# A change to a kernel

A Trainium2 kernel in Tile. Each change is traced through the code before it is run; then its result is given, and at the end why.

## The inputs

From the reference program:

~~~python
D_MODEL = 1024
BATCH = 1
SEQ = 256
DEPTH = 2
CTX_LEN = 256
GRID_W = 64
DA_HEADS = 6
DA_DIM = 32
DA_VDIM = 2 * DA_DIM
MLA_HEADS = 6
MLA_NOPE = 64
MLA_ROPE = 32
MLA_VDIM = 64
MLA_Q_RANK = 256
MLA_KV_RANK = 128
RET_HEADS = 4
RET_DIM = 64
RET_CHUNK = 128
DA_WIDTH = DA_HEADS * DA_VDIM
MLA_WIDTH = MLA_HEADS * MLA_VDIM
RET_WIDTH = RET_HEADS * RET_DIM
MIX_WIDTH = DA_WIDTH + MLA_WIDTH + RET_WIDTH
IN_SPLIT_SIZES = (DA_HEADS * 2 * DA_DIM, DA_HEADS * 2 * DA_DIM, DA_HEADS * DA_VDIM,
                  MLA_Q_RANK, MLA_KV_RANK, MLA_ROPE,
                  RET_WIDTH, RET_WIDTH, RET_WIDTH, RET_WIDTH)
IN_COLS = sum(IN_SPLIT_SIZES)
ATTN_ROT_DIM = 32
ROPE_BASE = 10000.0
Q_BLOCK = 128
N_EXPERTS = 16
N_GROUPS = 4
EXPERTS_PER_GROUP = N_EXPERTS // N_GROUPS
TOPK_GROUP = 1
TOP_K = 2
D_EXPERT = 512
ROUTED_SCALE = 1.0
N_MOD = 6
ALPHA = (2 * DEPTH) ** 0.25
BETA = (8 * DEPTH) ** -0.25
LN_EPS = 1e-5
RMS_EPS = 1e-6
~~~

The reference program's inputs, by name, type and shape:

~~~text
x: float32 [1, 256, 1024]
c: float32 [1, 1024]
ctx: float32 [1, 256, 1024]
c_ctx: float32 [1024]
w_ada: float32 [2, 1024, 6144]
b_ada: float32 [2, 6144]
w_in: float32 [2, 1024, 2592]
da_lambda: float32 [2, 4, 32]
da_subln: float32 [2, 64]
mla_q_norm: float32 [2, 256]
mla_w_uq: float32 [2, 256, 576]
mla_kv_norm: float32 [2, 128]
mla_w_ukv: float32 [2, 128, 768]
ret_decay_f: float32 [2, 4]
ret_decay_b: float32 [2, 4]
w_out: float32 [2, 1024, 1024]
ln1_g: float32 [2, 1024]
ln1_b: float32 [2, 1024]
router_w: float32 [1024, 16]
router_b: float32 [16]
exp_w1: float32 [2, 16, 1024, 512]
exp_w3: float32 [2, 16, 1024, 512]
exp_w2: float32 [2, 16, 512, 1024]
ln2_g: float32 [2, 1024]
ln2_b: float32 [2, 1024]
~~~

## The kernel

This version passes the check below. Parts that the changes do not touch are left out, as marked.

~~~python
import math
from contextlib import ExitStack
import numpy as np
import concourse.bass as bass
import concourse.tile as tile
from concourse import mybir
F32 = mybir.dt.float32
F32R = mybir.dt.float32r
BF = mybir.dt.bfloat16
I32 = mybir.dt.int32
AF = mybir.ActivationFunctionType
ALU = mybir.AluOpType
AX = mybir.AxisListType
# ... lines 14 to 17 left out
LN_EPS = 1e-5
# ... lines 19 to 89 left out
    slots = np.array([s for plan in PLANS for s in sum(plan, [])])
# ... lines 91 to 100 left out
        self.tiles = {}
# ... lines 102 to 104 left out
    def add_ring(self, pool, bufs, tag, limit, halves=False, most=None):
# ... lines 106 to 159 left out
def build(tc, x_in, ctx_in, wada, win, wout, wexp, wqkv, rw, prm_in, bro_in, lnr, cst_in, out, dbg=None):
# ... lines 161 to 163 left out
    V, A = Engine(nc.vector, load, "V"), Engine(nc.scalar, load, "A")
    G, T, S = nc.gpsimd, nc.tensor, nc.sync
# ... lines 166 to 179 left out
        for _, w in CHUNKS:
# ... lines 181 to 232 left out
    cp = es.enter_context(tc.tile_pool(name="cp", bufs=1))
    ring = es.enter_context(tc.tile_pool(name="ring", bufs=1))
    hlp = es.enter_context(tc.tile_pool(name="hlp", bufs=4))
# ... lines 236 to 254 left out
    ident = C("ident")
    eps_l = cp.tile([128, 1], F32, name="eps_l")
    V.memset(eps_l, LN_EPS)
    one = cp.tile([128, 1], F32, name="one")
    V.memset(one, 1.0)
    mean_of = cp.tile([128, 1], F32, name="mean_of")
    V.memset(mean_of, 1.0 / 1024)
    tab = cp.tile([128, 1], F32, name="tab")
# ... lines 263 to 265 left out
    def copy(out, in_, eng=None):
        if eng is None:
            n = int(np.prod(out.shape[1:]))
            eng = "A" if load["A"] + n / 1.2 + 170 < load["V"] + n / 0.96 + 70 else "V"
        if eng == "A":
            A.copy(out, in_)
        else:
            V.tensor_copy(out, in_)
    def level():
        load["A"] = load["V"] = 0.0
    def acc():
        return ps.tile([128, 512], F32, tag="acc", name="acc", bufs=2)
    def tpb():
        return ps.tile([128, 512], F32, tag="tp", name="tp", bufs=2)
    def sbig():
        return ps.tile([128, 1024], F32, tag="s", name="s", bufs=2)
# ... lines 282 to 288 left out
        T.matmul(o, lhsT=lh, rhs=rh, start=start, stop=False, skip_group_check=True)
        T.matmul(o, lhsT=lh, rhs=rl, start=False, stop=False, skip_group_check=True)
        T.matmul(o, lhsT=ll, rhs=rh, start=False, stop=stop, skip_group_check=True)
# ... lines 292 to 312 left out
        A.activation(t1, t1, AF.Exp, scale=-1.0)
        V.tensor_scalar_add(t2, t1, 1.0)
        A.activation(t3, t2, AF.Ln)
        V.tensor_scalar(ueq, t2, 1.0, None, op0=ALU.is_equal)
# ... lines 317 to 332 left out
    modT = [cp.tile([128, 6, 8, 2], F32, name=f"modT{l}") for l in range(2)]
# ... lines 334 to 374 left out
        tp = tpb()
# ... lines 376 to 395 left out
    def spread(dst, src, q0, scale=1.0):
# ... lines 397 to 411 left out
    class Norm:
        def __init__(self, pool, n, bufs=2):
            self.st = pool.tile([128, n, 2, 6], F32, tag="bst", name="bst", bufs=bufs)
            self.mv = pool.tile([128, n, 2], F32, tag="bmv", name="bmv", bufs=bufs)
# ... lines 416 to 419 left out
        def finish(self, shift):
            mv, rs = self.mv, self.rs
# ... lines 422 to 446 left out
            h = p.tile([128, 8, w], F32R, tag="A", name=nm + "H")
# ... lines 448 to 478 left out
    def attention(l, mx, at, hH, hL, mix):
# ... lines 480 to 482 left out
        tiles = range(NT)
# ... lines 484 to 556 left out
        kT = mx.tile([96, 6, 512], F32, tag="A", name="kT")
# ... lines 558 to 632 left out
        sums = at.tile([128, NT, 16], F32, name="sums")
# ... lines 634 to 636 left out
        def mean_square(b):
            sq = at.tile([128, 512], F32, tag="w5", name="sq", bufs=3)
# ... lines 639 to 684 left out
                KK = [hlp.tile([128, 2, 512], F32R, tag="wh", name="KK") for _ in range(2)]
# ... lines 686 to 710 left out
        def da(b, s):
# ... lines 712 to 714 left out
            for hd in range(2):
                row_ = 2 * b + hd
# ... lines 717 to 755 left out
        dx = hlp.tile([128, 2, 512], F32, tag="wh", name="dx")
# ... lines 757 to 766 left out
        for d_, (lp, lgx, tab, pc) in enumerate(((lpf, lgf, "cp1", "rp"), (lpb, lgb, "cm", "p"))):
            for p_ in range(2):
                A.activation(XI[:, d_, p_], C(tab), AF.Exp, scale=lp[:, p_:p_ + 1])
            A.activation(zeta[:, d_], lgx, AF.Exp, scale=C(pc))
            A.activation(cd[:, d_], lp, AF.Exp, scale=128.0)
# ... lines 772 to 774 left out
        for dst, src, c0 in ((rkT, zkv, 0), (rqT, zqg, 0), (gT, zqg, 256)):
            for p_ in range(2):
                tp = tpb()
                for i in tiles:
                    T.transpose(tp[:, 128 * i:128 * i + 128], src[:, i, c0 + 128 * p_:c0 + 128 * p_ + 128], ident)
                copy(dst[:, p_, :], tp[:, :W])
# ... lines 781 to 783 left out
        for d_ in range(2):
            for p_ in range(2):
                G.tensor_tensor(qx[d_][:, p_].rearrange("p (i t) -> p i t", t=128),
                                rqT[:, p_].rearrange("p (i t) -> p i t", t=128),
                                XI[:, d_, p_].unsqueeze(1).to_broadcast([128, NT, 128]), op=ALU.mult)
        U = at.tile([128, 6, 2, 128], F32, name="U", tag="U")
        jobs = [(0, 2), (0, 3), (1, 3), (1, 2), (0, 0), (1, 1)]
        for n, (d_, i) in enumerate(jobs):
            kz = at.tile([128, 4, 64], F32, tag="tok", name="kz", bufs=3)
            G.tensor_tensor(kz, zkv[:, i, 0:256].rearrange("p (h d) -> p h d", d=64),
                            zeta[:, d_, :].unsqueeze(2).to_broadcast([128, 4, 64]), op=ALU.mult)
            o = acc()
# ... lines 796 to 798 left out
            V.scalar_tensor_tensor(U[:, n], o[:, :256].rearrange("p (a b) -> p a b", a=2), 64.0,
                                   C("blk").unsqueeze(1).to_broadcast([128, 2, 128]), op0=ALU.mult, op1=ALU.mult)
# ... lines 801 to 803 left out
        for p_ in range(2):
            cf, cb_ = cd[:, 0, p_:p_ + 1], cd[:, 1, p_:p_ + 1]
            V.scalar_tensor_tensor(ST[:, 0, p_], U[:, 0, p_], cf, U[:, 1, p_], op0=ALU.mult, op1=ALU.add)
            V.scalar_tensor_tensor(ST[:, 1, p_], U[:, 2, p_], cb_, U[:, 3, p_], op0=ALU.mult, op1=ALU.add)
            V.scalar_tensor_tensor(ST[:, 2, p_], ST[:, 0, p_], cf, U[:, 4, p_], op0=ALU.mult, op1=ALU.add)
            V.scalar_tensor_tensor(ST[:, 3, p_], ST[:, 1, p_], cb_, U[:, 5, p_], op0=ALU.mult, op1=ALU.add)
# ... lines 810 to 812 left out
        for i in tiles:
# ... lines 814 to 816 left out
            o = sbig()
# ... lines 818 to 825 left out
        for p_ in range(2):
            o = acc()
            for i in tiles:
                oc = o[:, 128 * i:128 * i + 128]
                first = True
                for d_, st in ((0, sf), (1, sb_)):
                    if i in st:
                        T.matmul(oc, lhsT=st[i][:, p_], rhs=qx[d_][:, p_, 128 * i:128 * i + 128],
                                 start=first, stop=False, skip_group_check=True)
                        first = False
                for e in range(2):
                    T.matmul(oc[64 * e:64 * e + 64], lhsT=zkv[:, i, 256 + 128 * p_ + 64 * e:320 + 128 * p_ + 64 * e],
                             rhs=AR[i][:, 2 * e + p_], start=False, stop=True, skip_group_check=True)
            copy(mix[:, 6 + p_, :], o[:, :W])
            mean_square(6 + p_)
            G.tensor_tensor(mix[:, 6 + p_, :], mix[:, 6 + p_, :], gT[:, p_, :], op=ALU.mult)
            fill(1)
        sc_mla = 96 ** -0.5
        def mla(hp, s):
            nk = 512 if s == 0 else 256
            ATs = []
            for e in range(2):
                h = 2 * hp + e
                o = sbig()
# ... lines 850 to 860 left out
                for qt in range(2):
                    A.activation(P[:, qt, :nk], v[:, qt], AF.Exp, bias=mxv[:, qt:qt + 1], scale=sc_mla,
                                 accum_out=sums[:, 2 * s + qt, 10 + h:11 + h])
# ... lines 864 to 869 left out
        for hp in range(3):
# ... lines 871 to 876 left out
            else:
                V.reciprocal(Rr[:, :, 8 + 2 * hp:10 + 2 * hp], sums[:, :, 8 + 2 * hp:10 + 2 * hp])
# ... lines 879 to 884 left out
        V.reciprocal(Rr[:, :, 14:16], sums[:, :, 14:16])
# ... lines 886 to 888 left out
    def second_norm(l):
        xT, x2 = x1t["T"][:, 0], x1t["t"]
        for k in range(8):
            V.tensor_scalar(xT[:, k], xT[:, k], gains("ln2g", l)[:, k:k + 1], gains("ln2b", l)[:, k:k + 1], op0=ALU.mult,
                            op1=ALU.add)
        for i in range(2):
            for n in range(2):
                tp = tpb()
                for k in range(4):
                    T.transpose(tp[:, 128 * k:128 * k + 128], xT[:, 4 * n + k, 128 * i:128 * i + 128], ident)
                copy(x2[:, i, 512 * n:512 * n + 512], tp)
    mixer = Mix(0)
    at_stack = ExitStack()
    at = at_stack.enter_context(tc.tile_pool(name="at0", bufs=1, side="right"))
# ... lines 903 to 915 left out
    for l in range(DEPTH):
# ... lines 917 to 919 left out
        tiles = range(NT)
        ns = 1 if last else 2
        if l:
            at_stack = ExitStack()
            at = at_stack.enter_context(tc.tile_pool(name=f"at{l}", bufs=1, side="right"))
# ... lines 925 to 937 left out
        for b in by_time:
            copy(mH[:, b, :], mix[:, b, :])
# ... lines 940 to 946 left out
        lnp = lns.enter_context(tc.tile_pool(name=f"lnp{l}", bufs=1))
# ... lines 948 to 964 left out
        tp = tpb()
        for s in range(ns):
            for a in range(2):
                G.tensor_tensor(rws[:, s, :, 16 * a:16 * a + 16], rwt, rt_of[l][:, 1 + a, s].unsqueeze(2).to_broadcast([128, 8, 16]),
                                op=ALU.mult)
            for k in range(8):
                T.matmul(tp[:, 32 * s:32 * s + 32], lhsT=one.to_broadcast([128, 128]), rhs=rws[:, s, k],
                         start=(k == 0), stop=(k == 7), skip_group_check=True)
        V.tensor_copy(csum.rearrange("p s c -> p (s c)"), tp[:, :32 * ns])
        lgt = acc()
        lgs = lnp.tile([128, NT, 16], F32, name="lgs")
        rbs = ExitStack()
        for i in tiles:
            st = i // 2
            m2r, gpr, bpr = rowt[3 * st:3 * st + 3]
# ... lines 980 to 982 left out
            xT = lnp.tile([128, 8, 128], F32, tag="xT", name="xT", bufs=2)
            halves = [slice(512 * n, 512 * n + 512) for n in range(2)]
            os_ = []
            for n in range(2):
                o = acc() if n else sbig()[:, 0:512]
# ... lines 988 to 1007 left out
            for n, c in enumerate(halves):
                tn = lnp.tile([128, 512], F32, tag="tn", name="tn", bufs=3)
                V.tensor_mul(tn, os_[n], m2r[:, c])
                V.scalar_tensor_tensor(xn[:, c], xn[:, c], ALPHA, tn, op0=ALU.mult, op1=ALU.add)
                tp = tpb()
                for k in range(4):
                    T.transpose(tp[:, 128 * k:128 * k + 128], xn[:, 512 * n + 128 * k:512 * n + 128 * k + 128], ident)
                A.copy(xT[:, 4 * n:4 * n + 4, :], tp.rearrange("p (k t) -> p k t", t=128))
                for k in range(4 * n, 4 * n + 4):
                    T.matmul(lgt[:, 16 * i:16 * i + 16], lhsT=xT[:, k, :], rhs=rws[:, st, k, 0:16], start=(k == 0),
                             stop=(k == 7), skip_group_check=True)
                nrm.half(0, n, xn[:, c])
            mean, rs, shift = nrm.finish(True)[0]
            lg_ = lgs[:, i]
            V.scalar_tensor_tensor(lg_, csum[:, st, 0:16], mean, lgt[:, 16 * i:16 * i + 16], op0=ALU.mult, op1=ALU.subtract)
            V.tensor_scalar(lg_, lg_, rs, -1.0, op0=ALU.mult, op1=ALU.mult)
            V.tensor_tensor(lg_, lg_, csum[:, st, 16:32], op=ALU.add)
            if i == NT - 1:
                A.activation(tab, rs, AF.Sigmoid)
            A.activation(xn, xn, AF.Identity, bias=shift, scale=rs)
            for c, eng in zip(halves, (V, G)):
                eng.tensor_tensor(h2[:, c], xn[:, c], gpr[:, c], op=ALU.mult)
                eng.tensor_tensor(h2[:, c], h2[:, c], bpr[:, c], op=ALU.add)
# ... lines 1031 to 1035 left out
        def small(name, shape, dt=F32):
            return rp_.tile([128] + shape, dt, name=name)
        scr = small("scr", [NT, 16])
        A.activation(scr, lgs, AF.Sigmoid)
        if not last:
            xT = x1t["T"]
            ab = lnp.tile([128, 2, 8], F32, name="ab")
            for a, g in enumerate(("ln1g", "ln1b")):
                V.tensor_scalar_mul(ab[:, a], gains(g, l), ALPHA)
            for k in range(8):
                tp = tpb() if k % 2 else sbig()[:, 0:512]
                for i in tiles:
                    T.transpose(tp[:, 128 * i:128 * i + 128], x1[:, i, 128 * k:128 * k + 128], ident)
                A.activation(xT[:, :, k], tp.rearrange("p (s t) -> p s t", s=2), AF.Identity, bias=ab[:, 1, k:k + 1],
                             scale=ab[:, 0, k:k + 1])
# ... lines 1051 to 1054 left out
        V.tensor_tensor(cho, scr, B("rb")[:, None, :].to_broadcast([128, NT, 16]), op=ALU.add)
# ... lines 1056 to 1066 left out
        V.tensor_tensor(g2, g2, g3, op=ALU.max)
# ... lines 1068 to 1070 left out
        def first_max(v, desc, n, outm):
            V.reduce_max(r1, v, axis=AX.X)
            V.tensor_tensor(outm, v, r1.unsqueeze(2).to_broadcast([128, NT, n]), op=ALU.is_equal)
            V.tensor_tensor(outm, outm, desc[:, None, :].to_broadcast([128, NT, n]), op=ALU.mult)
            V.reduce_max(r1, outm, axis=AX.X)
            V.tensor_tensor(outm, outm, r1.unsqueeze(2).to_broadcast([128, NT, n]), op=ALU.is_equal)
# ... lines 1077 to 1080 left out
        gb = gm.rearrange("p i g -> p (i g)").unsqueeze(2).to_broadcast([128, NT * 4, 4])
        V.tensor_tensor(cmv, cho.rearrange("p i (g e) -> p (i g) e", e=4), gb, op=ALU.mult)
        gneg = small("gneg", [NT * 4])
        V.tensor_scalar(gneg, gm.rearrange("p i g -> p (i g)"), 1e30, -1e30, op0=ALU.mult, op1=ALU.add)
        V.tensor_tensor(cmv, cmv, gneg.unsqueeze(2).to_broadcast([128, NT * 4, 4]), op=ALU.add)
# ... lines 1086 to 1088 left out
        V.scalar_tensor_tensor(cm, o1, -2e30, cm, op0=ALU.mult, op1=ALU.add)
# ... lines 1090 to 1094 left out
        pp = acc()
        for i in tiles:
            T.matmul(pp[:, 16 * i:16 * i + 16], lhsT=tri_b, rhs=seb[:, i, :], start=True, stop=(i == 0),
                     skip_group_check=True)
            for j in range(i):
                T.matmul(pp[:, 16 * i:16 * i + 16], lhsT=ones_b, rhs=seb[:, j, :], start=False, stop=(j == i - 1),
                         skip_group_check=True)
        for j in tiles:
            T.matmul(pp[:, 16 * NT:16 * NT + 16], lhsT=ones_b, rhs=seb[:, j, :], start=(j == 0), stop=(j == NT - 1))
        per_expert = small("pos1", [NT, 16])
        V.scalar_tensor_tensor(per_expert, pp[:, :16 * NT].rearrange("p (i e) -> p i e", e=16), 1.0, se, op0=ALU.add,
# ... lines 1106 to 1108 left out
        def on_tiles(pos, p):
            n = pos.shape[2]
            def bc(name):
                return CL(name)[:, None, 0:n].to_broadcast([128, NT, n])
# ... lines 1113 to 1115 left out
            V.scalar_tensor_tensor(pos, p, -1.0, t, op0=ALU.add, op1=ALU.add)
# ... lines 1117 to 1119 left out
        V.scalar_tensor_tensor(key, pp[:, 16 * NT:16 * NT + 16], 16.0, C("keya"), op0=ALU.mult, op1=ALU.add)
# ... lines 1121 to 1124 left out
        V.tensor_tensor(s256, key.unsqueeze(1).to_broadcast(bc3), key.unsqueeze(2).to_broadcast(bc3), op=ALU.is_gt)
        V.reduce_sum(rank, s256, axis=AX.X)
        V.tensor_tensor(slot_of, rank.unsqueeze(1).to_broadcast(bc3), CL("srank").unsqueeze(2).to_broadcast(bc3),
                        op=ALU.is_equal)
        def by_slot(dst, src):
            V.tensor_tensor(s256, slot_of, src.unsqueeze(1).to_broadcast(bc3), op=ALU.mult)
            V.reduce_sum(dst, s256, axis=AX.X)
# ... lines 1132 to 1135 left out
        _, regs = nc.values_load_multi_w_load_instructions(
            eidi[0:1, 0:16], engines=[mybir.EngineType.SP], min_val=0, max_val=NE - 1,
            skip_runtime_bounds_check_because="the numbers of the sixteen experts")
        slot_expert.update({(l, s): r for s, r in enumerate(regs)})
# ... lines 1140 to 1144 left out
        for i in tiles:
# ... lines 1146 to 1148 left out
        ex = exs.enter_context(tc.tile_pool(name=f"ex{l}", bufs=1))
# ... lines 1150 to 1152 left out
        def gates_of():
            V.tensor_mul(gt, scr, se)
            den = small("den", [NT])
            V.reduce_sum(den, gt, axis=AX.X)
            V.reciprocal(den, den)
            V.tensor_tensor(gt, gt, den.unsqueeze(2).to_broadcast([128, NT, 16]), op=ALU.mult)
        def tiles_beyond():
            nxf = small("nxf", [1])
            V.reduce_sum(nxf, VX.rearrange("p m e -> p (m e)"), axis=AX.X)
            nxi = small("nxi", [1], I32)
            V.tensor_copy(nxi, nxf)
            return nc.values_load(nxi[0:1, 0:1], min_val=0, max_val=16 * NM,
                                  skip_runtime_bounds_check_because="at most so many tiles for each expert")
        def next_beyond():
# ... lines 1167 to 1170 left out
            V.reduce_max(xr, wxf, axis=AX.X)
# ... lines 1172 to 1174 left out
            V.reduce_sum(eo, wx.rearrange("p m e -> p e m"), axis=AX.X)
            xs_ = small("xs", [16])
            xb = small("xb", [1])
            V.reduce_sum(xs_[:, :NM], wx, axis=AX.X)
            V.tensor_mul(xs_[:, :NM], xs_[:, :NM], C("iota")[:, 1:NM + 1])
            V.reduce_sum(xb, xs_[:, :NM], axis=AX.X)
# ... lines 1181 to 1184 left out
            V.reduce_sum(ef, xs_, axis=AX.X)
# ... lines 1186 to 1188 left out
            V.tensor_tensor(t16, posm, eo[:, None, :].to_broadcast([128, NT, 16]), op=ALU.mult)
            V.reduce_sum(pj, t16, axis=AX.X)
            V.tensor_scalar(pj, pj, xb, None, op0=ALU.subtract)
            V.tensor_tensor(t16, gts[:, :, :, 0], eo[:, None, :].to_broadcast([128, NT, 16]), op=ALU.mult)
            gj = small("gj", [NT, 2])
            V.reduce_sum(gj[:, :, 0], t16, axis=AX.X)
# ... lines 1195 to 1200 left out
        def beyond_products(xo, ei, yy, halves_of_tile):
            e_reg = nc.values_load(ei[0:1, 0:1], engines=[mybir.EngineType.SP], min_val=0, max_val=NE - 1,
                                   skip_runtime_bounds_check_because="the number of one of the sixteen experts")
            hh = sbig()
            uo = ex.tile([128, 512], F32, tag="u", name="uo", bufs=2)
            for c in range(6):
# ... lines 1207 to 1214 left out
                if c == 3:
# ... lines 1216 to 1218 left out
                    tp = tpb()
                    for k in range(4):
                        T.transpose(tp[:, 128 * k:128 * k + 128], uo[:, 128 * k:128 * k + 128], ident)
                    V.tensor_copy(xo[0], tp.rearrange("p (k t) -> p k t", t=128))
                if c >= 4:
                    for k in range(2):
                        kk = 2 * (c - 4) + k
                        for n in range(2):
                            T.matmul(yy[:, 512 * n:512 * n + 512], lhsT=xo[0][:, kk, :],
                                     rhs=wt[k][:, 512 * n:512 * n + 512], start=(kk == 0),
                                     stop=(kk == 3), skip_group_check=True)
        halves = [slice(512 * n, 512 * n + 512) for n in range(2)]
        plan = PLANS[l]
        NX = len(plan)
# ... lines 1233 to 1238 left out
        def ones_at(t):
            Os[t] = []
            for i in tiles:
                O = rp_.tile([128, 128], F32, tag="O", name="O", bufs=2 * NT)
                for n, s in enumerate(slots_of(l, t)):
# ... lines 1244 to 1246 left out
                    else:
                        V.scalar_tensor_tensor(O, C("iota"), pos, O, op0=ALU.is_equal, op1=ALU.add)
                Os[t].append(O)
        def sums_at(o, O, of):
            for i in tiles:
                T.matmul(o, lhsT=O[i], rhs=of(i), start=(i == 0), stop=(i == NT - 1), skip_group_check=True)
        def gates_at(t, O, o):
# ... lines 1254 to 1256 left out
            def take(dst):
                for n, (_, p0, np_) in enumerate(plan[t]):
                    V.tensor_copy(dst[p0:p0 + np_], o[p0:p0 + np_, 2 * n:2 * n + 1])
            return take
        def transposed_ones(dst, O):
            tp = tpb()
            for i in tiles:
                T.transpose(tp[:, 128 * i:128 * i + 128], O[i], ident)
            copy(dst, tp[:, 0:W])
        def mm6(ops, start, stop, order):
            same = ops[0][0] is ops[1][0]
            for j, ps_ in enumerate(order):
                for n, (o, lh, ll, rh, rl) in enumerate(ops):
                    T.matmul(o, lhsT=ll if ps_ == 2 else lh, rhs=rl if ps_ == 1 else rh,
                             start=start and j == 0 and not (same and n), stop=stop and j == 2 and not (same and not n),
                             skip_group_check=True)
        PF = 512
        def wsplit(raw):
            h = hlp.tile([128, 1024], F32R, tag="wh", name="wh")
            lo = hlp.tile([128, 1024], F32R, tag="wl", name="wl")
            A.copy(h, raw)
            c = 1024 - PF
            V.tensor_tensor(lo[:, :c], raw[:, :c], h[:, :c].bitcast(F32), op=ALU.subtract)
            G.tensor_tensor(lo[:, c:], raw[:, c:], h[:, c:].bitcast(F32), op=ALU.subtract)
            return h, lo
        def up(t, between):
            o = sbig()
            x = xs_of.pop(t)
            for c in range(4):
# ... lines 1286 to 1295 left out
                else:
                    for c2 in range(2):
                        raw = ws.take()
                        for q in range(2):
                            kk = 4 * (c % 2) + 2 * c2 + q
                            for r0, r1, e in groups(t):
                                T.matmul(o[r0:r1, halves[c // 2]], lhsT=x[:, kk, r0:r1], rhs=raw[e][:, halves[q]],
                                         start=(kk == 0), stop=(kk == 7), skip_group_check=True)
# ... lines 1304 to 1306 left out
            u = ex.tile([128, 512], F32, tag="u", name="u", bufs=2)
# ... lines 1308 to 1311 left out
        def hidden(t):
            u = us[t]
            tp = tpb()
            for k in range(4):
                T.transpose(tp[:, 128 * k:128 * k + 128], u[:, 128 * k:128 * k + 128], ident)
            uH = ex.tile([128, 4, 128], F32R, tag="uH", name="uH", bufs=2)
            d = uH.rearrange("p k t -> p (k t)")
            if len(plan[t]) == 1:
                uL = ex.tile([128, 4, 128], F32R, tag="uL", name="uL", bufs=2)
                A.copy(d, tp)
                V.tensor_sub(uL.rearrange("p k t -> p (k t)"), tp, d.bitcast(F32))
                us[t] = uH, uL
            else:
                copy(d.bitcast(F32), tp)
                us[t] = uH[:].bitcast(F32)
        def down(t, between=((),) * 4, final=None):
            o = sbig()
            u = us.pop(t)
            if len(plan[t]) == 1:
                uH, uL = u
                for kk in range(4):
# ... lines 1333 to 1335 left out
                    mm6([(o[:, halves[n]], uH[:, kk, :], uL[:, kk, :], h[:, halves[n]], lo[:, halves[n]])
# ... lines 1337 to 1341 left out
            else:
                for kk in range(4):
                    raw = ws.take()
                    for n in range(2):
                        for r0, r1, e in groups(t):
                            T.matmul(o[r0:r1, halves[n]], lhsT=u[:, kk, r0:r1], rhs=raw[e][:, halves[n]],
                                     start=(kk == 0), stop=(kk == 3), skip_group_check=True)
# ... lines 1349 to 1352 left out
            for n in range(2):
                yH = ex.tile([128, 512], F32R, tag="yH", name="yH", bufs=2)
                yL = ex.tile([128, 512], F32R, tag="yL", name="yL", bufs=2)
                src = o[:, halves[n]]
                if final is not None:
                    ym = ex.tile([128, 512], F32, tag="u", name="ym", bufs=2)
                    V.tensor_mul(ym, src, final[:, halves[n]])
                    src = ym
                A.copy(yH, src)
# ... lines 1362 to 1370 left out
        for i in tiles:
            for x in (first_two, gts):
                G.tensor_scalar(x[:, i, :, 1], C("p").to_broadcast([128, x.shape[2]]), 1.0, 128.0 * i + 1.0, op0=ALU.mult,
                                op1=ALU.add)
        V.tensor_copy(first_two[:, :, :, 0], gt[:, :, 0:2])
        def at_slots():
            by_slot(cnt, pp[:, 16 * NT:16 * NT + 16])
            for i in tiles:
# ... lines 1379 to 1382 left out
            V.tensor_tensor(end, end, cnt, op=ALU.add)
            for m in range(NM):
                V.tensor_scalar(VX[:, m, :], end, 128.0 * (m + 1), None, op0=ALU.is_gt)
        if last:
            at_slots()
            f = x1t["f"]
            G.memset(f, 0.0)
            gains1 = ex.tile([16, 128], F32, name="gains1")
            for n in range(2):
                nc.scalar.dma_start(gains1[8 * n:8 * n + 8], lnr[n, l].rearrange("(k c) -> k c", c=128))
            def first_gain(which, op):
                lr = ex.tile([128, 1024], F32, name="lr")
                spread(lr, gains1, 8 * which, ALPHA)
                for i in tiles:
                    G.tensor_tensor(x1[:, i, :], x1[:, i, :], lr, op=op)
            def pick(dst, O):
                for k2 in range(2):
                    tp = tpb()
                    for kk in range(4):
                        k = 4 * k2 + kk
                        for i in tiles:
                            T.matmul(tp[:, 128 * kk:128 * kk + 128], lhsT=h2a[:, i, 128 * k:128 * k + 128], rhs=O[i],
                                     start=(i == 0), stop=(i == NT - 1), skip_group_check=True)
                    copy(dst[:, 4 * k2:4 * k2 + 4, :].rearrange("p k t -> p (k t)"), tp)
            def dispatch(j):
                xs_of[j] = ex.tile([128, 8, 128], F32, tag="x", name="x", bufs=2)
                pick(xs_of[j], Os[j])
            def to_tokens(j):
# ... lines 1411 to 1414 left out
                gates_at(j, O, acc())(gms[j])
            def combine(j, n, dst):
                yH, yL = ys_of[j][n]
                for i in tiles:
                    oc = acc()
                    OT = OTs[j][:, 128 * i:128 * i + 128]
                    T.matmul(oc, lhsT=OT, rhs=yH, start=True, stop=False, skip_group_check=True)
                    T.matmul(oc, lhsT=OT, rhs=yL, start=False, stop=True, skip_group_check=True)
                    d = dst(i)[:, halves[n]]
                    V.tensor_add(d, d, oc)
            def combines(j):
                return [lambda n=n: combine(j, n, lambda i: f[:, i]) for n in range(2)]
# ... lines 1427 to 1435 left out
            m5r = ex.tile([128, 1024], F32, name="m5r")
            spread(m5r, rows_of[l], 48)
            with tc.manual_schedule(engines=only_pe):
                for j in range(1, NX):
# ... lines 1440 to 1444 left out
                    if j + 1 < NX:
                        ones_at(j + 1)
                    up(j, steps)
                    if j in (2, 4):
                        first_gain(j // 2 - 1, (ALU.mult, ALU.add)[j // 2 - 1])
                    if j + 1 < NX:
# ... lines 1451 to 1453 left out
                hidden(NX - 1)
                first, second = combines(NX - 2)
                def so_far():
                    for i in tiles:
                        for c in halves:
                            G.tensor_tensor(f[:, i, c], f[:, i, c], m5r[:, c], op=ALU.mult)
                            G.tensor_tensor(x1[:, i, c], x1[:, i, c], f[:, i, c], op=ALU.add)
                down(NX - 1, [[first], [second, so_far], [], []], m5r)
                for n in range(2):
                    combine(NX - 1, n, lambda i: x1[:, i])
# ... lines 1464 to 1467 left out
            for _ in range(3):
                ws.drop_ring()
            with tc.For_i(0, tiles_beyond(), 1):
                ei, pj, gj = next_beyond()
                gp = acc()
                O = [ones_beyond(i, pj) for i in tiles]
                for i in tiles:
                    T.transpose(gp[:, 128 * i:128 * i + 128], O[i], ident)
# ... lines 1476 to 1478 left out
                ot = ex.tile([128, 512], F32, tag="u", name="ot", bufs=2)[:, 0:W]
                V.tensor_copy(ot, gp[:, 0:W])
                xo = ex.tile([128, 8, 128], F32, name="xo", tag="x", bufs=2)
                pick(xo, O)
                yy = sbig()
                beyond_products((xo[:, 0:4], xo[:, 4:8]), ei, yy, from_ring)
                for n in range(2):
                    yo = ex.tile([128, 512], F32, tag="yH", name="yo", bufs=2)
                    V.scalar_tensor_tensor(yo, yy[:, halves[n]], gpl, m5r[:, halves[n]], op0=ALU.mult, op1=ALU.mult)
                    for i in tiles:
                        oc = acc()
                        T.matmul(oc, lhsT=ot[:, 128 * i:128 * i + 128], rhs=yo, start=True, stop=True)
                        V.tensor_add(x1[:, i, halves[n]], x1[:, i, halves[n]], oc)
            for i in tiles:
                nrm = Norm(ex, 1)
                for c in halves:
                    nrm.half(0, c.start // 512, x1[:, i, c])
                mean, rs, shift = nrm.finish(False)[0]
                for c in halves:
                    r = x1[:, i, c]
                    V.scalar_tensor_tensor(r, r, mean, g2r[:, c], op0=ALU.subtract, op1=ALU.mult)
                    V.scalar_tensor_tensor(r, r, rs, b2r[:, c], op0=ALU.mult, op1=ALU.add)
                    (S if i else nc.scalar).dma_start(out[128 * i:128 * i + 128, c], r)
            rbs.close()
        else:
            tmpi = small("tmpi", [1])
            NXG = 3
            xg = [ex.tile([128, 1024], F32, name=f"xg{n}", tag=f"xg{n}") for n in range(NXG)]
            for t in xg:
                A.activation(t.rearrange("p (a b) -> p a b", b=128), ident.unsqueeze(1).to_broadcast([128, 8, 128]),
                             AF.Copy, scale=0.0)
            def gather(x, ll):
                gi = rp_.tile([128, 1], I32, tag="gi", name="gi", bufs=4)
                V.tensor_scalar(tmpi, ll[:, 1:2], 0.0, BIG, op0=ALU.is_equal, op1=ALU.mult)
                V.scalar_tensor_tensor(gi, ll[:, 1:2], -1.0, tmpi, op0=ALU.add, op1=ALU.add)
                G.indirect_dma_start(out=x, out_offset=None, in_=h2d[:, :],
                                     in_offset=bass.IndirectOffsetOnAxis(ap=gi, axis=0),
                                     bounds_check=W - 1, oob_is_err=False)
            def lists(t):
                ll = acc()
                take = gates_at(t, Os[t], ll)
                gather(xg[t % NXG], ll)
                gms[t] = rp_.tile([128, 1], F32, tag="gp", name="gp", bufs=NXG + 2)
                take(gms[t])
            def to_tokens(t):
                OTs[t] = rp_.tile([128, W], F32R, tag="OT", name="OT", bufs=NXG + 3)
                transposed_ones(OTs[t], Os.pop(t))
            def place(dst, x, ll=None):
                for g in range(2):
                    tp = tpb()
                    for k in range(4):
                        T.transpose(tp[:, 128 * k:128 * k + 128], x[:, 512 * g + 128 * k:512 * g + 128 * k + 128], ident)
                    d = dst[:, 4 * g:4 * g + 4, :].rearrange("p k t -> p (k t)")
                    A.copy(d, tp)
                    if ll is not None:
                        V.tensor_sub(ll[:, 4 * g:4 * g + 4, :].rearrange("p k t -> p (k t)"), tp, d.bitcast(F32))
            def tokens(t):
                xH = ex.tile([128, 8, 128], F32R, tag="xH", name="xH")
                if len(plan[t]) == 1:
                    xL = ex.tile([128, 8, 128], F32R, tag="xL", name="xL")
                    place(xH, xg[t % NXG], xL)
                    xs_of[t] = xH, xL
# ... lines 1541 to 1556 stand in the diff
                return [hlp.tile([128, 1024], F32R, tag=t, name="wo")[:].bitcast(F32) for t in ("wh", "wl")]
            def combines(t):
                return [[lambda k=k: combine(t, k) for k in (2 * q, 2 * q + 1)] for q in range(4)]
            level()
            with tc.manual_schedule(engines=only_pe):
                for t in range(2):
                    ones_at(t)
                    lists(t)
                ws.pump(after=gms[1])
                for t in range(2):
                    to_tokens(t)
                at_slots()
                ones_at(2)
                lists(2)
                to_tokens(2)
                tokens(0)
                for t in range(NX):
                    steps = combines(t - 2) if t > 1 else [[] for _ in range(4)]
                    if t:
                        steps[0].insert(0, lambda t=t: hidden(t - 1))
                    if t + NXG < NX:
                        ones_at(t + NXG)
                    up(t, steps)
                    if t + 1 < NX:
                        tokens(t + 1)
                    more = [[], [lambda t=t: lists(t + NXG)], [], [lambda t=t: to_tokens(t + NXG)]]
                    if t + NXG >= NX:
                        more = [[]] * 4
                    if t:
                        down(t - 1, more)
                    else:
                        for x in sum(more, []):
                            x()
                hidden(NX - 1)
            with tc.For_i(0, tiles_beyond(), 1):
                ei, pj, gj = next_beyond()
                O = [rp_.tile([128, 128], F32, tag="O", name="O", bufs=2 * NT) for _ in tiles]
                for i in tiles:
                    V.tensor_scalar(O[i], C("iota"), pj[:, i:i + 1], None, op0=ALU.is_equal)
                ll = acc()
                sums_at(ll[:, 0:2], O, lambda i: gj[:, i])
                gather(xg[0], ll)
                gpl = small("gpl", [1])
                V.tensor_copy(gpl, ll[:, 0:1])
                ot = rp_.tile([128, W], F32R, tag="OT", name="ot", bufs=NXG + 3)[:].bitcast(F32)
                transposed_ones(ot, O)
                xo = ex.tile([128, 8, 128], F32R, tag="xH", name="xo")[:].bitcast(F32)
                place(xo, xg[0])
                yy = sbig()
                beyond_products((xo[:, 0:4], xo[:, 4:8]), ei, yy, from_hlp)
                yo = ex.tile([128, 8, 128], F32R, tag="xL", name="yo")[:].bitcast(F32)
                V.tensor_scalar_mul(yo, yy.rearrange("p (k c) -> p k c", c=128), gpl)
                for k in range(8):
# ... lines 1610 to 1647 stand in the diff
                stats.append(r)
            rbs.close()
            mixer = Mix(l + 1)
            hH, hL = mixer.pair("h", 512)
            for s in range(2):
                c = slice(256 * s, 256 * s + 256)
                for g in range(4):
                    x = xT[:, s, 2 * g:2 * g + 2]
                    for a, op in ((0, ALU.mult), (1, ALU.add)):
                        (G if g % 2 and a else V).tensor_tensor(x, x, stats[s][:, a:a + 1].to_broadcast([128, 2, 256]), op=op)
                    hf = tile2(("u", "uH", "uL")[g % 3], "hf")
                    for kk in range(2):
                        k = 2 * g + kk
                        A.activation(hf[:, kk], x[:, kk], AF.Identity, bias=hsc[:, 1, k, s:s + 1], scale=hsc[:, 0, k, s:s + 1])
                    A.copy(hH[:, 2 * g:2 * g + 2, c], hf)
                    for kk in range(2):
                        k = 2 * g + kk
                        (G if kk else V).tensor_tensor(low(hL, k)[:, 0, c], hf[:, kk], hH[:, k, c].bitcast(F32),
                                                       op=ALU.subtract)
        exs.close()
        hps.close()
    es.close()
_IN = ["x_in", "ctx_in", "wada", "win", "wout", "wexp", "wqkv", "rw", "prm", "bro", "lnr", "cst"]
def layout(i):
    a = {k: np.asarray(v) for k, v in i.items()}
    c = np.ascontiguousarray
    r = {}
    r["x_in"] = c(a["x"].reshape(256, 1024))
    r["ctx_in"] = c(a["ctx"].reshape(256, 1024))
    r["wada"] = c(a["w_ada"].reshape(2, 8, 128, 3, 2048).transpose(0, 3, 1, 2, 4))
    parts = []
    for l in range(2):
        w = a["w_in"][l]
        p = []
        for name, n in CHUNKS:
            m = np.concatenate([w[:, lo:hi] for lo, hi in CHUNK_COLS[name]], axis=1)
# ... lines 1684 to 1690 left out
    r["wexp"] = np.concatenate([e1, e3, e2], axis=2)
    wq = a["mla_w_uq"].reshape(2, 2, 128, 576).transpose(0, 2, 1, 3).reshape(2, 128, 1152)
    wkv = a["mla_w_ukv"].reshape(2, 128, 6, 2, 64).transpose(0, 1, 3, 2, 4).reshape(2, 128, 768)
    r["wqkv"] = np.concatenate([wq, wkv], axis=2)
# ... lines 1695 to 1697 left out
    dec = np.stack([a["ret_decay_f"], a["ret_decay_b"]], axis=1)
    lgp = np.repeat(dec.reshape(8, 2), 64, axis=1).T
    r["prm"] = c(np.concatenate([
        cols(a["c"], 8), cols(a["c_ctx"], 8), np.concatenate([a["da_subln"].T] * 2, axis=0),
        cols(a["mla_q_norm"], 4), cols(a["mla_kv_norm"], 2), lgp, cols(a["ln1_g"], 16), cols(a["ln1_b"], 16),
        cols(a["ln2_g"], 16), cols(a["ln2_b"], 16), cols(a["b_ada"], 96)], axis=1))
# ... lines 1704 to 1718 left out
~~~

## The check

Each version is built for the chip and then run in the instruction-level simulator with its race detector on. The run must end, and the outputs must be finite and agree with the reference within bounds. A version can fail by a data race, a semaphore race, a deadlock, NaN or inf, wrong values, a read of memory that it has not written, or a refusal by the build. The simulator fills memory that was never written with NaN and refuses most reads of bytes that still belong to an earlier tile. Tile gives a tile its slot at its first write; tiles of one tag take their slots in the order in which the code first writes them, while other ready work may be reordered; a deadlock over slots is found when the kernel is built.

## Change 1, to the kernel above

~~~diff
--- before.py
+++ after.py
@@ -1541,16 +1541,21 @@
                 else:
                     xs_of[t] = xH[:].bitcast(F32)
                     place(xs_of[t], xg[t % NXG])
-            def add_to_stream(k, oc):
+            def add_to_stream(k, oc, share=False):
                 for s in range(2):
+                    if share and s:
+                        t = tile2("uL", "t")[:, 0]
+                        A.activation(t, oc[:, 256:512], AF.Copy, scale=modT[l][:, 5, k, 1:2])
+                        G.tensor_tensor(xT[:, 1, k], xT[:, 1, k], t, op=ALU.add)
+                        continue
                     V.scalar_tensor_tensor(xT[:, s, k], oc[:, 256 * s:256 * s + 256], modT[l][:, 5, k, s:s + 1],
                                            xT[:, s, k], op0=ALU.mult, op1=ALU.add)
-            def combine(t, k):
+            def combine(t, k, share=False):
                 c = slice(128 * (k % 4), 128 * (k % 4) + 128)
                 oc = acc()
                 for n, y in enumerate(ys_of[t][k // 4]):
                     T.matmul(oc, lhsT=y[:, c], rhs=OTs[t], start=(n == 0), stop=(n == 1), skip_group_check=True)
-                add_to_stream(k, oc)
+                add_to_stream(k, oc, share)
             def tile2(tag, name):
                 return ex.tile([128, 2, 256], F32, tag=tag, name=name, bufs=2)
             def from_hlp():
@@ -1610,38 +1615,58 @@
                     oc = acc()
                     T.matmul(oc, lhsT=yo[:, k], rhs=ot, start=True, stop=True)
                     add_to_stream(k, oc)
-            st = sbig()
+            means = [tpb()[:, 0:256] for _ in range(2)]
+            sums = {}
+            def stats_of(s, k):
+                x = xT[:, s, k]
+                T.matmul(means[s], lhsT=mean_of.to_broadcast([128, 128]), rhs=x, start=(k == 0), stop=(k == 7),
+                         skip_group_check=True)
+                sq = tile2("uH", "sq")[:, 0]
+                A.activation(sq, x, AF.Square)
+                if k == 0:
+                    sums[s] = sq
+                else:
+                    new = ex.tile([128, 256], F32, tag=f"sums{s}", name="sums")
+                    (G if s else V).tensor_tensor(new, sums[s], sq, op=ALU.add)
+                    sums[s] = new
             with tc.manual_schedule(engines=only_pe):
                 down(NX - 1, combines(NX - 2))
                 for k in range(8):
-                    combine(NX - 1, k)
-                    last_sq = tile2("uL" if k % 2 else "uH", "sq").rearrange("p s t -> p (s t)")
-                    A.activation(last_sq, xT[:, :, k], AF.Square)
-                    for n, x in enumerate((xT[:, :, k], last_sq.rearrange("p (s t) -> p s t", s=2))):
-                        for i in tiles:
-                            T.matmul(st[:, 8 * k + 2 * i + n:8 * k + 2 * i + n + 1], lhsT=x[:, i // 2, 128 * (i % 2):128 * (i % 2) + 128],
-                                     rhs=mean_of, start=True, stop=True, skip_group_check=True)
+                    combine(NX - 1, k, True)
+                    if k:
+                        stats_of(0, k - 1)
+                stats_of(0, 7)
+                for k in range(8):
+                    stats_of(1, k)
             for _ in range(2):
                 ws.drop_ring()
             ws.rings[0]["limit"] = 10 ** 9
             ws.known = marks["known", 1]
             ws.pump()
-            A.activation(tab, last_sq[:, 0:1], AF.Sqrt, bias=eps_l, scale=0.0)
-            mv = small("mv", [4, 2])
-            ab_ = small("ab_", [2, 4])
-            V.reduce_sum(mv.rearrange("p i a -> p (i a)"), st[:, 0:64].rearrange("p (k j) -> p j k", j=8), axis=AX.X)
-            V.tensor_tensor(ab_[:, 0], mv[:, :, 0], mv[:, :, 0], op=ALU.mult)
-            V.scalar_tensor_tensor(ab_[:, 0], mv[:, :, 1], LN_EPS, ab_[:, 0], op0=ALU.add, op1=ALU.subtract)
-            V.reciprocal(ab_[:, 0], ab_[:, 0])
-            A.activation(ab_[:, 0], ab_[:, 0], AF.Sqrt)
-            V.scalar_tensor_tensor(ab_[:, 1], mv[:, :, 0], -1.0, ab_[:, 0], op0=ALU.mult, op1=ALU.mult)
+            A.activation(tab, sums[0][:, 0:1], AF.Sqrt, bias=eps_l, scale=0.0)
             stats = []
+            st = sbig()
             for s in range(2):
-                tp = tpb()
+                row_ = small(f"mean{s}", [256])
+                A.copy(row_[0:1], means[s][0:1])
+                o = st[:, 512 * s:512 * s + 4]
+                for i in range(2):
+                    c = slice(128 * i, 128 * i + 128)
+                    T.matmul(o[:, i:i + 1], lhsT=row_[0:1, c], rhs=one[0:1], start=True, stop=True, skip_group_check=True)
+                    T.matmul(o[:, 2 + i:3 + i], lhsT=sums[s][:, c], rhs=mean_of, start=True, stop=True, skip_group_check=True)
+                mv = small(f"mv{s}", [4])
+                ab_ = small(f"ab{s}", [2, 2])
+                V.tensor_copy(mv, o)
+                V.tensor_tensor(ab_[:, 0], mv[:, 0:2], mv[:, 0:2], op=ALU.mult)
+                V.scalar_tensor_tensor(ab_[:, 0], mv[:, 2:4], LN_EPS, ab_[:, 0], op0=ALU.add, op1=ALU.subtract)
+                V.reciprocal(ab_[:, 0], ab_[:, 0])
+                A.activation(ab_[:, 0], ab_[:, 0], AF.Sqrt)
+                V.scalar_tensor_tensor(ab_[:, 1], mv[:, 0:2], -1.0, ab_[:, 0], op0=ALU.mult, op1=ALU.mult)
+                tp = acc()
                 for a in range(2):
                     for i in range(2):
                         c = 256 * a + 128 * i
-                        T.matmul(tp[:, c:c + 128], lhsT=ab_[:, a, 2 * s + i:2 * s + i + 1].to_broadcast([128, 128]), rhs=ident,
+                        T.matmul(tp[:, c:c + 128], lhsT=ab_[:, a, i:i + 1].to_broadcast([128, 128]), rhs=ident,
                                  start=True, stop=True, skip_group_check=True)
                 r = tile2("yH", "r")
                 A.copy(r.rearrange("p a t -> p (a t)"), tp)
~~~

### Trace

1. The diff, hunk by hunk.
 - `add_to_stream(k, oc, share=False)`: with `share`, the s=1 half goes through `tile2("uL", "t")[:, 0]`, an ACT copy scaled by `modT[l][:, 5, k, 1:2]`, then a G add into `xT[:, 1, k]`. `combine` passes `share` on.
 - `st = sbig()` moves down; `means` is two `tpb()` halves (PSUM tag "tp", bufs=2).
 - `stats_of(s, k)` adds a matmul into `means[s]`, a square into `tile2("uH", "sq")[:, 0]`, and a running sum in `ex.tile([128, 256], F32, tag=f"sums{s}", name="sums")`.
 - The last combine loop calls `stats_of(0, k - 1)`, then `stats_of(0, 7)`, then eight calls for s=1.
 - The tail uses per-s `row_`, `mv`, `ab_`, `st` columns 512*s to 512*s+3, and `tp = acc()` in place of `tpb()`.

2. The shared path in `add_to_stream`. `oc` is a [128, 512] PSUM tile; ACT reads columns 256 to 511, which ScalarE may do. G reads `xT` and `t`, both SBUF, so GpSimd never touches PSUM. `t` has 256 elements, matching `xT[:, 1, k]`. The slot is 2*256*4 = 2048 bytes, the same as `uL` at 4*128*4. For k=0..7 eight "uL" tiles rotate over two slots; the third waits for the first one's G add, which depends only on earlier work. The s=0 half stays on V and writes `xT[:, 0, k]`, other bytes. `tile2` is defined after `add_to_stream` but before any call, and is closed over. Closed.

3. Do the two halves of `oc` collide in PSUM? ACT and V both read one bank of `oc`. The Trainium skill's PSUM page says reads by two engines of one bank and quadrant collide, and the Tile scheduler serialises same-bank pairs of two engines within a tensor. Its `BankOverlapTracker` closes this.

4. The tiles in `means`. Each `tpb()` is [128, 512] F32, one bank, and the `[:, 0:256]` view is written first at `stats_of(0, 0)` and `stats_of(1, 0)`. Are other "tp" tiles first written in between while both slots are held? `down(NX - 1, combines(NX - 2))` precedes, and its printed lines use `sbig`; the combines use `acc`. The tail takes `acc()` for its broadcast, so no third "tp" tile is needed before `A.copy(row_[0:1], means[s][0:1])` frees them. Accumulation: s=0 runs k=0..7 with start at 0 and stop at 7 in one bank, s=1 in the other bank, so no `first_mm` clears the other group's bits. Closed.

5. The operands of the statistics. `mean_of.to_broadcast([128, 128])` as `lhsT` holds 1/1024, so each row of `means[s]` is the mean over the model dimension, a [128, 256] result from a 256-column `rhs`. `row_[0:1, c]` against `one[0:1]` has K=1, M=128, N=1, giving the mean per token; `sums[s][:, c]` against `mean_of` gives the mean of squares. `row_` is written only in partition 0, and only partition 0 is read. Columns 0-1 and 2-3 of `o` agree with `mv[:, 0:2]` and `mv[:, 2:4]`. `st` is [128, 1024], so columns 0..3 and 512..515 lie in two banks, and no group there spans two matmuls. Values are consistent.

6. Order of the calls. `combine(NX - 1, k, True)` at k=1 precedes `stats_of(0, 0)`, so `xT[:, 0, 0]` is final. The s=1 calls follow all eight combines, so `xT[:, 1, k]` is final in trace order, and the dependency tracking carries the G add to the reads. Closed.

7. The running sum: how many slots has tag "sums0"? The pool line is `ex = exs.enter_context(tc.tile_pool(name=f"ex{l}", bufs=1))`. The call `ex.tile([128, 256], F32, tag=f"sums{s}", name="sums")` gives no `bufs`, unlike `tile2`, whose call has `bufs=2`. Tiles of one tag share the pool's `bufs` slots, so "sums0" has one slot and so has "sums1".

8. The trips by hand, s=0.
 - k=0: `sums[0] = sq`, a "uH" tile; no "sums0" tile exists yet.
 - k=1: `new` is tile #1 of "sums0". Its first write is the V add of `sums[0]` (uH) and the new `sq`. The slot is free; #1 takes it. Then `sums[0] = new`. Both "uH" tiles are released after this add.
 - k=2: `new` is tile #2 of "sums0". Its first write is `tensor_tensor(new, sums[s], sq, op=ALU.add)` with `sums[0]` = #1.

9. Can #2 obtain a slot at k=2? The only slot belongs to #1. The release of #1 depends on every accessor of #1, and this add is an accessor: it reads #1 as its first input. The add cannot be placed until #2 has a slot, and the slot is not free until the add has been placed and done. The two wait on each other.

10. Could #2 be read as an in-place update of #1? An in-place form would name the same tile as output and input. Here a separate `ex.tile(...)` call makes a new tile object each trip, and no line in `stats_of` lets #1 go before the add. Reordering other ready work does not help, since the cycle consists of one instruction and its own input's release. The same cycle stands at `stats_of(1, 2)` with "sums1" on G.

11. Is the branch actually built? The code stands in the `else` of `if last:`, taken for l=0 with DEPTH = 2, in a static Python loop, so k=2 is always traced.

12. Remaining places. `tp = acc()` holds 512 F32 columns, and `c` reaches 256+128+128 = 512, within it. `A.activation(tab, sums[0][:, 0:1], ...)` has scale 0.0 and a [128, 1] output; it would read the last sum tile, valid if that tile existed. `r` takes tag "yH", 2048 bytes as before. New space is about 1 KiB each for "sums0", "sums1", "mean0" and "mean1"; a pool total cannot be formed from the printed lines.

13. Weighing. Steps 2 to 6 close for bank use, values and order. Step 9 leaves a self-dependency over a single slot, met on every schedule and found when the slots are allocated, before any instruction is simulated. A space refusal is an earlier competitor, and nothing printed shows one. The forecast is that the build stops on a slot deadlock at the k=2 sum.

Verdict before the run: it deadlocks (chance of passing: 4 in 100).

### Result

The version deadlocked.

~~~text
DeadlockException: Deadlock detected!
Tile wh_7067 (needed by I-7069, InstTensorCopy from kernel.py::158) is waiting for a slot of tag 'wh' (without tag= or offset=, a tile's tag is its name) of pool 'hlp' (bufs=4); all of that tag's slots are held by wh_6984, wh_6988, wh_6994, wh_6998.
Tile w150_7075 (needed by I-7076, InstDMACopy from kernel.py::135) is waiting for a slot of tag 'w' of pool 'ring' (bufs=3); all of that tag's slots are held by w147_6858, w148_6992, w149_7002.
Tile sums_6760 (needed by I-6761, InstTensorTensor from kernel.py::158) is waiting for a slot of tag 'sums0' of pool 'ex0' (bufs=1); all of that tag's slots are held by sums_6748.
Tile sq_6782 (needed by I-6783, InstActivation from kernel.py::158) is waiting for a slot of tag 'uH' of pool 'ex0' (bufs=2); all of that tag's slots are held by sq_6758, sq_6770.
If the tiles on a line above must be live at the same time, raise bufs= for their tag or give some of them another tag.
  line 1740, in kernel: with tile.TileContext(nc, schedule_with_timeline_sim=True) as tc:
~~~

## Trying a fix

Step 9 found it: at k=2 `new` is sums_6760, whose first write I-6761 reads sums_6748, holder of the one 'sums0' slot of pool 'ex0' (bufs=1). 'sums1' repeats it. The repair must let the sum grow without a second live tile; adding in place needs no space.

~~~diff
--- before.py
+++ after.py
@@ -1622,12 +1622,11 @@
                 T.matmul(means[s], lhsT=mean_of.to_broadcast([128, 128]), rhs=x, start=(k == 0), stop=(k == 7),
                          skip_group_check=True)
-                sq = tile2("uH", "sq")[:, 0]
-                A.activation(sq, x, AF.Square)
                 if k == 0:
-                    sums[s] = sq
+                    sums[s] = ex.tile([128, 256], F32, tag=f"sums{s}", name="sums")
+                    A.activation(sums[s], x, AF.Square)
                 else:
-                    new = ex.tile([128, 256], F32, tag=f"sums{s}", name="sums")
-                    (G if s else V).tensor_tensor(new, sums[s], sq, op=ALU.add)
-                    sums[s] = new
+                    sq = tile2("uH", "sq")[:, 0]
+                    A.activation(sq, x, AF.Square)
+                    (G if s else V).tensor_tensor(sums[s], sums[s], sq, op=ALU.add)
             with tc.manual_schedule(engines=only_pe):
                 down(NX - 1, combines(NX - 2))
~~~

Each of "sums0" and "sums1" now has one tile, first written by the square at k=0, and the seven adds update the same bytes in place. Each `sq` is released by its own add, so "uH" keeps rotating. Slots and sizes equal those of the failing version. The waits on 'wh' and 'w' are likely consequences of the stalled sum. A space refusal or a second fault in the tail that the deadlock hid remains possible. Chance of passing: 85 in 100.

The patched version passed the check.

The run confirms that the patch removes the stop over slots and that the rest of the change passes this check; the patched version was not run on a chip. The patch cures the fault. The try's sentence that the repair must do without a second live tile was too strict: a second slot for each of the two tags would also break the cycle, at about 1 KiB more per partition for each, and that form was not run. The patch gives up nothing of the change and no overlap, since each add already had to wait for the one before it. "sums1" is mended by the same lines, though no run tested it alone. That the waits on 'wh' and 'w' only followed from the stalled sum fits the pass.

## Why change 1 failed

The deciding rule comes from Tile's slot rules: a tile takes its slot at its first write, and the slot is freed only after all accessors of the tile that holds it. An instruction that first writes one tile of a one-slot tag while reading another can therefore never be placed. Before the change the statistics had no running sum: each square went straight from `last_sq` into matmuls, so no tile there was built from an earlier one of its own tag.

On a chip. The build stops while the instructions are being ordered, so no program exists and nothing reaches a chip.

The trace in hindsight. Steps 7 to 9 decided it, and they hold.

Step 4 rested partly on left-out lines of `down`. Step 12 could form no space total; no space refusal appeared, and the patched version, which keeps the rest of the change and the same number of slots, passed. That pass also settles the doubts closed in steps 2 to 6 for this check. The second cycle that step 10 names, on "sums1", stands in no message: the build stopped at "sums0", and the patch removed both.

To carry over. When the instruction that first writes a tile also reads an earlier tile of the same tag, as in a running sum that makes a new tile per trip, check that the tag has at least two slots, counting the pool's default `bufs` where the call gives none, or update the one tile in place.
